# A change to a kernel

A Trainium2 kernel in raw Bass. Each change is traced through the code before it is run; then its result is given, and at the end why.

## The inputs

From the reference program:

~~~python
D_MODEL = 1024
BATCH = 1
SEQ = 1024
DEPTH = 2
DEC_BATCH = 8
DEC_SEQ = 8
PAST_LEN = 2048
PAGE_SIZE = 128
CONV_DIM = D_MODEL // 4
CONV_GROUPS = 4
CONV_W = 3
HG_WIDTH = D_MODEL // 4
HG_HEADS = 4
HG_DK = HG_WIDTH // HG_HEADS
HG_DV = HG_WIDTH // HG_HEADS
HG_CHUNK = 64
ATT_WIDTH = D_MODEL // 2
HEAD_DIM = 64
N_HEADS = ATT_WIDTH // HEAD_DIM
N_KV = 4
KV_WIDTH = N_KV * HEAD_DIM
IDX_HEADS = 8
IDX_DIM = 32
TOPK_MAX = 256
Q_BLOCK = 128
MIX_WIDTH = CONV_DIM + HG_WIDTH + ATT_WIDTH
N_MEM = 256
X_HEADS = 4
X_HEAD_DIM = 128
X_WIDTH = X_HEADS * X_HEAD_DIM
D_FF = 4 * D_MODEL
ROPE_THETA = 10000.0
LN_EPS = 1e-5
DN_ALPHA = (2 * DEPTH) ** 0.25
DN_BETA = (8 * DEPTH) ** -0.25
SPLIT_SIZES = (CONV_DIM, CONV_DIM, CONV_DIM, HG_WIDTH, HG_WIDTH, HG_WIDTH, HG_WIDTH,
               ATT_WIDTH, KV_WIDTH, KV_WIDTH, IDX_HEADS * IDX_DIM, IDX_DIM, IDX_HEADS)
SPLIT_POINTS = tuple(int(s) for s in np.cumsum(SPLIT_SIZES)[:-1])
N_IN = sum(SPLIT_SIZES)
F32 = jnp.float32
~~~

The reference program's inputs, by name, type and shape:

~~~text
x_prompt: float32 [1, 1024, 1024]
x_sample: float32 [8, 8, 1024]
cache_k: float32 [2, 160, 128, 4, 64]
cache_v: float32 [2, 160, 128, 4, 64]
cache_kidx: float32 [2, 160, 128, 32]
state_hgrn: float32 [2, 8, 4, 64, 64]
state_conv: float32 [2, 8, 2, 256]
cache_mem_k: float32 [2, 8, 256, 4, 128]
cache_mem_v: float32 [2, 8, 256, 4, 128]
page_table: int32 [8, 16]
mem_prompt: float32 [1, 256, 1024]
w_in: float32 [2, 1024, 3112]
w_conv: float32 [2, 3, 256]
hg_lb_logits: float32 [2, 256]
hg_norm: float32 [2, 256]
w_out: float32 [2, 1024, 1024]
ln1_g: float32 [2, 1024]
ln1_b: float32 [2, 1024]
w_xq: float32 [2, 1024, 512]
w_xk: float32 [2, 1024, 512]
w_xv: float32 [2, 1024, 512]
w_xo: float32 [2, 512, 1024]
ln2_g: float32 [2, 1024]
ln2_b: float32 [2, 1024]
w_up: float32 [2, 1024, 4096]
w_down: float32 [2, 4096, 1024]
ln3_g: float32 [2, 1024]
ln3_b: float32 [2, 1024]
~~~

## The kernel

This version passes the check below. Parts that the changes do not touch are left out, as marked.

~~~python
from contextlib import ExitStack, contextmanager
import concourse.bass as bass
from concourse import mybir
F32 = mybir.dt.float32
F32R = mybir.dt.float32r
BF16 = mybir.dt.bfloat16
U8 = mybir.dt.uint8
I32 = mybir.dt.int32
ALU = mybir.AluOpType
ACT = mybir.ActivationFunctionType
AX = mybir.AxisListType.X
P = 128
D = 1024
# ... lines 14 to 17 left out
TOK = SEQ + NS
NT = SEQ // P + 1
KC = D // P
PAST, PAGE = 2048, 128
NPG = PAST // PAGE
# ... lines 23 to 27 left out
DFF = 4 * D
# ... lines 29 to 52 left out
for _name, _w in (("X", NT * D), ("A", KC * TOK), ("W", 8192), ("S", 4224 + LS), ("M", 2304 + SW),
# ... lines 54 to 57 left out
NHEAD = OFF["W"]
RR = OFF["S"]
# ... lines 60 to 70 left out
def rows(t):
    return P if t < NT - 1 else NS
def build(nc, i, o):
    ctx = ExitStack()
    with ctx:
# ... lines 76 to 79 left out
        msk = ctx.enter_context(nc.sbuf_tensor("msk", [P, NMASK], U8))
        par = ctx.enter_context(nc.sbuf_tensor("par", [P, NPAR], F32))
        small = ctx.enter_context(nc.sbuf_tensor("small", [P, 192], F32))
        pages = ctx.enter_context(nc.sbuf_tensor("pages", [1, DB * NPG], I32))
        krow = ctx.enter_context(nc.sbuf_tensor("kidx_rows", [P, 2 * NPG + 1], I32))
        kvrow = ctx.enter_context(nc.sbuf_tensor("kv_rows", [P, DB * NPG], I32))
        ps = ctx.enter_context(nc.psum_tensor("ps", [P, 8 * 512], F32))
        sems, stacks, rest = [], [ctx], {}
        s_kit = ctx.enter_context(nc.semaphore("cached_kidx"))
        s_kvp = [ctx.enter_context(nc.semaphore(f"kv_gathered{n}")) for n in range(3)]
# ... lines 90 to 122 left out
        eps_t = small[:, 8:9]
        w_idx = small[:, 16:16 + NT * IH].rearrange("p (t h) -> p t h", t=NT)
        stat = small[:, 96:192]
# ... lines 126 to 128 left out
        with nc.Block() as block:
            @block.sync
            def _(sp):
# ... lines 132 to 138 left out
                sp.dma_start(stat[:, 0:4], i["lb_logits"]).then_inc(s_lb, 16)
                sp.dma_start(at("X", 0, NT, D)[:, 0:NT - 1, :], i["x_prompt"][0].rearrange("(t p) d -> p t d", p=P)
                             ).then_inc(s_x0, 16)
                sp.dma_start(at("X", 0, NT, D)[0:NS, NT - 1, :], i["x_sample"].rearrange("b t d -> (b t) d")
# ... lines 143 to 146 left out
            def _(dve):
                ch = Chain(dve, chd)
                l0, l1 = stat[:, 0:2], stat[:, 2:4]
                dve.memset(eps_t, EPS)
# ... lines 151 to 156 left out
                ch(dve.tensor_tensor(stat[:, 4:6], l0, l1, ALU.max))
                ch.mark(dve.tensor_tensor(stat[:, 6:8], l0, stat[:, 4:6], ALU.subtract))
                dve.tensor_tensor(stat[:, 8:10], l1, stat[:, 4:6], ALU.subtract).then_inc(s_lb, 1)
                dve.wait_ge(s_lb, 18)
                ch(dve.tensor_tensor(stat[:, 10:12], stat[:, 6:8], stat[:, 8:10], ALU.add))
                ch(dve.reciprocal(stat[:, 12:14], stat[:, 10:12]))
                ch.mark(dve.tensor_tensor(stat[:, 14:16], stat[:, 6:8], stat[:, 12:14], ALU.mult))
                ch(dve.tensor_tensor(stat[:, 16:18], stat[:, 8:10], stat[:, 12:14], ALU.mult))
                ch.mark(dve.memset(lb_tab[:, 0, :], 0.0))
                ch(dve.tensor_tensor(stat[:, 18:20], stat[:, 14:16], stat[:, 16:18], ALU.add))
                ch(dve.tensor_tensor(lb_tab[:, 1, :], stat[:, 18:20], stat[:, 14:16], ALU.subtract))
# ... lines 168 to 179 left out
            def _(act):
                act.wait_ge(s_lb, 17)
                act.wait_ge(chd, 2)
                act.activation(stat[:, 6:10], stat[:, 6:10], ACT.Exp).then_inc(s_lb, 1)
# ... lines 184 to 198 left out
        env = dict(nc=nc, i=i, o=o, at=at, cs=cs, bank=bank, tcol=tcol, ps=ps, sem=sem, ident=ident, ident16=ident16,
                   start16=start16, spread=spread, causal=causal, own=own, lb_tab=lb_tab, lb=lb, oml=oml,
                   eps_t=eps_t, w_idx=w_idx, stat=stat, chd=chd, cha=cha, chp=chp, s_kit=s_kit, s_kvp=s_kvp, krow=krow[:, 0:2 * NPG], kvrow=kvrow, msk=msk, par=par, pages=pages)
# ... lines 202 to 216 left out
        with nc.Block() as block:
            @block.sync
            def _(sp):
                X = at("X", 0, NT, D)
                sp.dma_start(o["y_prompt"][0].rearrange("(t p) d -> p t d", p=P), X[:, 0:NT - 1, :]).then_inc(s_yo, 16)
                sp.dma_start(o["y_sample"].rearrange("b t d -> (b t) d"), X[0:NS, NT - 1, :]).then_inc(s_yo, 16)
# ... lines 223 to 232 left out
def topk(e, dve, ch):
# ... lines 234 to 237 left out
    cnt, other = e["stat"][:, 0:n], e["stat"][:, 8:8 + n]
    thr, miss = e["stat"][:, 16:16 + n], e["stat"][:, 24:24 + n]
    thr_i, miss_i = thr.bitcast(I32), miss.bitcast(I32)
    def count(op):
        for i in (n - 1, n - 2):
            off, w, moff = sel[i]
            ch.mark(dve.tensor_scalar(M16[:, moff:moff + w], S[:, off:off + w], thr[:, i:i + 1], None, op, ALU.add,
                                      accum_out=cnt[:, i:i + 1]))
        for i in range(n - 2):
            off, w, moff = sel[i]
            ch.mark(dve.tensor_scalar(M16[:, moff:moff + w], S[:, off:off + w], thr[:, i:i + 1], None, op, ALU.add,
                                      accum_out=cnt[:, i:i + 1]))
# ... lines 250 to 306 left out
def index_block(e):
    nc, i, o, at, bank, tcol, sem, layer = (e[k] for k in ("nc", "i", "o", "at", "bank", "tcol", "sem", "layer"))
    ident, w_idx, ps = e["ident"], e["w_idx"], e["ps"]
    X = at("X", 0, NT, D)
# ... lines 311 to 323 left out
    r, rs = at("X", 0, 2, 2048), at("X", 4096, 2, 1024)
# ... lines 325 to 341 left out
    with nc.Block() as block:
        @block.sync
        def _(sp):
# ... lines 345 to 347 left out
            sp.dma_start(o["y_prompt"][0].rearrange("(t p) d -> p t d", p=P), X[:, 0:NT - 1, :]).then_inc(s_xo, 16)
            sp.dma_start(o["y_sample"].rearrange("b t d -> (b t) d"), X[0:NS, NT - 1, :]).then_inc(s_xo, 16)
# ... lines 350 to 361 left out
        def _(pe):
            for t in range(NT):
                R = rows(t)
                for half in range(2):
# ... lines 366 to 368 left out
                    for c in range(4):
                        ins = pe.transpose(bank(g % 4)[:, c * P:c * P + R],
                                           X[0:R, t, (4 * half + c) * P:(4 * half + c + 1) * P], ident[0:R, 0:R])
# ... lines 372 to 595 left out
def mixer_block(e):
# ... lines 597 to 600 left out
    qT = at("X", 0, 4, TOK)
    kT = at("X", 4 * TOK, 2, TOK)
    V = at("X", 6 * TOK, NT, 256)
# ... lines 604 to 625 left out
    s_hz, s_ap, s_ad, s_kp, s_ke, s_pp, s_sv, s_op, s_oe = (sem(n) for n in (
# ... lines 627 to 637 left out
    YT = at("A", 0, KC, TOK)
# ... lines 639 to 643 left out
    def st(n):
# ... lines 645 to 674 left out
    for g, (ta, tb) in enumerate(HG_GROUPS):
        first, stride = (8 * g + 9, 2) if g < 2 else (8 * g + 8, 1)
        for k, t in enumerate(range(ta, tb)):
            for job, d in (("turn", 0), ("out", 1), ("norm", 2), ("unit", 3 if g == 2 else 4)):
# ... lines 679 to 681 left out
    with nc.Block() as block:
        @block.sync
        def _(sp):
# ... lines 685 to 719 left out
            sp.dma_start(lay(o["hgrn_prompt"], layer).rearrange("l b (c h) k v -> (h k) (l b c) v", c=2),
                         st(NT - 1)).then_inc(s_co, 16)
# ... lines 722 to 728 left out
        def _(pe):
# ... lines 730 to 780 left out
            def heads_att(t, lhs, rhs, c0, m):
                nonlocal na
                R = rows(t)
                if na >= 2:
                    pe.wait_ge(s_ad, na - 1)
# ... lines 786 to 804 left out
            def tile_out(t):
                R = rows(t)
                pe.wait_ge(s_ad, products_until(t // 3, 7))
# ... lines 808 to 817 left out
                for c in range(2):
                    if t < NT - 1:
                        for hh in range(2):
                            values(c, hh)
                        for hh in range(2):
                            part = slice(64 * hh, 64 * hh + 64)
                            ins = pe.matmul(bank(5 + hh)[part, c * P:c * P + R], st(t)[part, c, :],
# ... lines 825 to 868 left out
            for k in range(len(work)):
# ... lines 870 to 882 left out
                if k == len(slots):
                    pe.wait_ge(s_ad, na)
# ... lines 885 to 893 left out
        def _(act):
# ... lines 895 to 960 left out
            def o_copied(t):
                R = rows(t)
                act.wait_ge(s_op, t + 1)
                for hh in range(2):
                    part = slice(64 * hh, 64 * hh + 64)
                    src = bank(5 + hh, 256)[part].rearrange("p (c s) -> p c s", c=2)[:, :, 0:R]
                    ins = act.activation(QT[part, :, tcol(t)], src, ACT.Square)
# ... lines 968 to 971 left out
            def root(t):
# ... lines 973 to 976 left out
                act.activation(x, x, ACT.Exp, scale=-0.5).then_inc(s_n3, 1)
# ... lines 978 to 992 left out
        def _(pool):
# ... lines 994 to 1064 left out
            ch(pool.memset(st(0), 0.0))
# ... lines 1066 to 1108 left out
        def _(dve):
# ... lines 1110 to 1143 left out
            def keep_att(t, n):
# ... lines 1145 to 1157 left out
                dve.copy_predicated(second(out, m), second(q, m), second(src, m)).then_inc(s_ad, 1)
                na += 1
            def state(t):
                if t < NT - 1:
# ... lines 1162 to 1167 left out
                    for c in range(2):
                        ins = dve.scalar_tensor_tensor(st(t + 1)[:, c, :], st(t)[:, c, :],
# ... lines 1170 to 1187 left out
            def unit(t):
# ... lines 1189 to 1197 left out
            for k in range(len(work)):
# ... lines 1199 to 1223 left out
                for t in todo(k, "unit"):
                    unit(t)
            ch.wait()
            keep(e, ch, "dve")
def attend_block(e):
    nc, i, o, at, bank, tcol, sem, layer = (e[k] for k in ("nc", "i", "o", "at", "bank", "tcol", "sem", "layer"))
    ident, ident16 = e["ident"], e["ident16"]
    qT, kT, V = at("X", 0, 4, TOK), at("X", 4 * TOK, 2, TOK), at("X", 6 * TOK, NT, 256)
    YT = at("A", 0, KC, TOK)
    M16 = at("M", 0, 2304 + SW).bitcast(BF16)
    KV = [[at(*x, NPG // 2, 512) for x in half] for half in (
        (("W", 0), ("W", 4096)), (("C", 0), ("C", 4096)), (("X", 0), ("S", 0)))]
# ... lines 1236 to 1238 left out
    stat = e["stat"]
    NM = stat[:, 0:12].rearrange("p (n h c) -> p n h c", n=3, h=2)
    RS, RI = stat[:, 12:18].rearrange("p (n h) -> p n h", n=3), stat[:, 18:24].rearrange("p (n h) -> p n h", n=3)
    ZM, ZN, ZS, ZI = stat[:, 24:29], stat[:, 29:30], stat[:, 30:31], stat[:, 32:34]
# ... lines 1243 to 1270 left out
    with nc.Block() as block:
# ... lines 1272 to 1412 left out
        def _(act):
            def exp(n, hh):
# ... lines 1415 to 1419 left out
                act.activation(x, x, ACT.Exp, bias=NM[:, n % 3, hh, last:last + 1], scale=-1.0,
                               accum_out=RS[:, n % 3, hh:hh + 1]).then_inc(s_ex, 1)
# ... lines 1422 to 1444 left out
            for bp in range(DB // 2):
                act.wait_ge(s_zm, bp + 1)
                act.activation(PS, PS, ACT.Exp, bias=ZN, scale=-1.0, accum_out=ZS).then_inc(s_ze, 1)
# ... lines 1448 to 1455 left out
        def _(dve):
# ... lines 1457 to 1468 left out
                n, a, b = chunks[ci]
                t, c = units[n]
                k = ci - of_unit[n][0]
                m0 = t * (t + 1) // 2 * P
                dve.wait_ge(s_ss, ci + 1)
                if k == 0 and n >= 3:
                    dve.wait_ge(s_tg, groups_of[n - 3][-1] + 1)
                if k:
                    dve.wait_ge(s_tt, 2 * ci)
                for hh in range(2):
                    dve.tensor_tensor_reduce(Pb[:, n % 3, hh, a:b], bank(2 * (ci % 2) + hh, b - a), M16[:, m0 + a:m0 + b],
                                             1.0, NM[:, n % 3, hh, k - 1:k] if k else 3e38, ALU.add, ALU.min,
                                             NM[:, n % 3, hh, k:k + 1]).then_inc(s_tt, 1)
            def scale(n, hh):
                W = (units[n][0] + 1) * P
                x, ri = Pb[:, n % 3, hh, 0:W], RI[:, n % 3, hh:hh + 1]
                dve.wait_ge(s_ex, 2 * n + hh + 1)
                ch(dve.reciprocal(ri, RS[:, n % 3, hh:hh + 1]))
                dve.tensor_scalar(x, x, ri, None, ALU.mult).then_inc(s_sc, 1)
            for n in range(2):
                for ci in of_unit[n]:
                    masked(ci)
            scale(0, 0)
            scale(0, 1)
            for n in range(NU):
                ahead = list(of_unit[n + 2]) if n + 2 < NU else []
                for hh in range(2):
                    for ci in ahead[hh:hh + 1]:
                        masked(ci)
                    if n + 1 < NU:
                        scale(n + 1, hh)
            def sample_keep(bp):
                if bp == 0:
                    dve.wait_ge(s_tg, NG)
                else:
                    dve.wait_ge(s_zt, 5 * bp)
                for k in range(5):
                    a, m = 512 * k, 5 * bp + k
                    b = min(a + 512, LS)
                    dve.wait_ge(s_zs, m + 1)
                    dve.tensor_scalar(PS[:, a:b], bank(m % 4, b - a), 0.0, None, ALU.add, ALU.min,
                                      accum_out=ZM[:, k:k + 1]).then_inc(s_zd, 1)
                dve.wait_ge(s_zd, 5 * bp + 5)
                dve.tensor_reduce(ZN, ZM, AX, ALU.min).then_inc(s_zm, 1)
            def sample_out(bp):
                for k in range(2):
                    part = slice(64 * k, 64 * k + 64)
                    for b2 in range(2):
                        dve.wait_ge(s_zw, bp + 1)
                        src = bank(6 + bp % 2)[part, P:2 * P].rearrange("p (b r k g s) -> p b r k g s", b=2, r=2, k=2, g=2)
                        s0 = SEQ + (2 * bp + b2) * DT
                        ins = dve.tensor_copy(YT[part, 4:8, s0:s0 + DT].rearrange("p (r g) s -> p r g s", r=2),
                                              src[:, b2, :, k, :, :])
                        if (k, b2) != (1, 1):
                            ch.mark(ins)
                ins.then_inc(s_zo, 1)
            sample_keep(0)
            for bp in range(DB // 2):
                for g in (1, 3):
                    dve.wait_ge(s_zt, 5 * bp + g + 1)
                    if bp and g == 1:
                        dve.wait_ge(s_zp, 2 * bp)
                    dve.tensor_copy(PTS[:, 4 * g:4 * g + 4, :].rearrange("p a b -> p (a b)"),
                                    bank(4 + (5 * bp + g) % 2)).then_inc(s_zcd, 1)
                dve.wait_ge(s_ze, bp + 1)
                ch(dve.reciprocal(ZI[:, bp % 2:bp % 2 + 1], ZS))
                dve.wait_ge(s_zp, 2 * bp + 2)
                if bp >= 2:
                    dve.wait_ge(s_zw, bp - 1)
                dve.tensor_scalar(YR[:, bp % 2, :], bank(6 + bp % 2, P), ZI[:, bp % 2:bp % 2 + 1], None, ALU.mult
                                  ).then_inc(s_zv, 1)
                if bp + 1 < DB // 2:
                    sample_keep(bp + 1)
                sample_out(bp)
            dve.wait_ge(s_zo, DB // 2)
            keep(e, ch, "dve")
class Norm:
    def __init__(self, e, name, X, lnt):
        self.e, self.X, self.g, self.b = e, X, lnt[:, 0:D], lnt[:, D:2 * D]
        sem = e["sem"]
# ... lines 1549 to 1593 stand in the diff
        ch(dve.scalar_tensor_tensor(a, r, v, r, ALU.mult, ALU.mult))
        ch(dve.tensor_scalar(a, a, -0.5, 1.5, ALU.mult, ALU.add))
        ch(dve.tensor_tensor(b, r, a, ALU.mult))
        x = self.X[0:R, t, :]
        dve.tensor_scalar(x, x, self.mv[0:R, 4 * k:4 * k + 1], b, ALU.subtract, ALU.mult).then_inc(self.unit, 1)
    def pool(self, ch, pool, t):
        R = rows(t)
        x = self.X[0:R, t, :]
        if t == 0:
            pool.wait_ge(self.in_, 32)
        pool.wait_ge(self.unit, t + 1)
        ch(pool.tensor_tensor(x, x, self.g[0:R], ALU.mult))
        pool.tensor_tensor(x, x, self.b[0:R], ALU.add).then_inc(self.ready, 1)
def out_block(e):
    nc, i, o, at, bank, tcol, sem, layer = (e[k] for k in ("nc", "i", "o", "at", "bank", "tcol", "sem", "layer"))
    ident, ps = e["ident"], e["ps"]
    X, YT = at("X", 0, NT, D), at("A", 0, KC, TOK)
    WO = at("W", 0, KC, D)
    MV, MKT = at(RR, 0, 2, 512), at(RR, 1024, XH, NMEM)
    MK = at(RR, 2048, 2, 512)
    MT = at(RR, 3072, KC, NMEM)
    WK, WV = at(RR, 5120, KC, 512), at(RR, 9216, KC, 512)
    ln = Norm(e, "ln1", X, at(RR, 13312, 2 * D))
    s_m = [sem(f"mem_in{n}") for n in range(3)]
    s_wo, s_xi = [sem(f"w_out{n}") for n in range(2)], [sem(f"x_back{n}") for n in range(2)]
    s_mp, s_me, s_mt, s_mte, s_mo = (sem(n) for n in ("mem_done", "mem_copied", "mem_turned", "mem_turn_copied", "mem_out"))
    s_op, s_oa, s_ht, s_he = (sem(n) for n in ("out_done", "out_added", "h_turned", "h_copied"))
    with nc.Block() as block:
        @block.sync
        def _(sp):
            w = lambda n: lay(i[n], layer).rearrange("l (k p) n -> p (l k) n", p=P)
            sp.dma_start(WO[:, 0:4, :], w("w_out")[:, 0:4, :]).then_inc(s_wo[0], 16)
            heads = lay(i["w_out"], layer)[:, 512:].rearrange("l (c h g d) n -> h g d (l c) n", c=2, h=2, g=2)
            for h in range(2):
                for g in range(2):
                    sp.dma_start(WO[64 * h:64 * h + 64, 4 + g:8:2, :], heads[h, g]).then_inc(s_wo[1], 16)
            sp.dma_start(X[:, 0:NT - 1, :], o["y_prompt"][0].rearrange("(t p) d -> p t d", p=P)).then_inc(s_xi[0], 16)
            sp.dma_start(X[0:NS, NT - 1, :], o["y_sample"].rearrange("b t d -> (b t) d")).then_inc(s_xi[1], 16)
            ln.load(sp, 0, layer)
            sp.dma_start(MT, i["memT"].rearrange("(k p) m -> p k m", p=P)).then_inc(s_m[0], 16)
            sp.dma_start(WK, w("w_xk")).then_inc(s_m[1], 16)
            sp.dma_start(WV, w("w_xv")).then_inc(s_m[2], 16)
            sp.wait_ge(s_me, 4)
            sp.dma_start(lay(o["mem_k"], layer).rearrange("l b (m p) d -> p (l b m) d", p=P), MK).then_inc(s_mo, 16)
            sp.dma_start(lay(o["mem_v"], layer).rearrange("l b (m p) d -> p (l b m) d", p=P), MV).then_inc(s_mo, 16)
            sp.wait_ge(s_mo, 32)
        @block.tensor
        def _(pe):
            def memory(n):
                w = (WK, WV)[n // 2]
                if n % 2 == 0:
                    pe.wait_ge(s_m[1 + n // 2], 16)
                for k in range(KC):
                    ins = pe.matmul(bank((6, 7, 2, 3)[n]), MT[:, k, (n % 2) * P:(n % 2 + 1) * P], w[:, k, :],
                                    start=(k == 0), stop=(k == KC - 1))
                ins.then_inc(s_mp, 1)
            def turn(t):
                R = rows(t)
                pe.wait_ge(ln.ready, t + 1)
                if t:
                    pe.wait_ge(s_he, 2 * t)
                for half in range(2):
                    for c in range(4):
                        k = 4 * half + c
                        ins = pe.transpose(bank(4 + half)[:, c * P:c * P + R], X[0:R, t, k * P:(k + 1) * P],
                                           ident[0:R, 0:R])
                    ins.then_inc(s_ht, 1)
            for t in range(NT):
                R = rows(t)
                if t >= 2:
                    pe.wait_ge(s_oa, t - 1)
                for k in range(KC):
                    if t == 0 and k % 4 == 0:
                        pe.wait_ge(s_wo[k // 4], (16, 64)[k // 4])
                    for a in range(2):
                        ins = pe.matmul(bank(2 * (t % 2) + a)[0:R, :], YT[:, k, tcol(t)], WO[:, k, 512 * a:512 * a + 512],
                                        start=(k == 0), stop=(k == KC - 1))
                ins.then_inc(s_op, 1)
                if t >= 2:
                    turn(t - 2)
# ... lines 1674 to 1687 left out
        def _(act):
# ... lines 1689 to 1698 left out
            for t in range(NT):
                ln.act(act, ch, t)
# ... lines 1701 to 1714 left out
        def _(pool):
            ch = chains(e, pool, "pool")
            for t in range(NT):
                ln.pool(ch, pool, t)
            keep(e, ch, "pool")
        @block.vector
        def _(dve):
# ... lines 1722 to 1725 left out
            for t in range(NT + 1):
                if t < NT:
                    R = rows(t)
                    dve.wait_ge(s_op, t + 1)
                    ins = dve.scalar_tensor_tensor(X[0:R, t, :], X[0:R, t, :], ALPHA,
# ... lines 1731 to 1733 left out
                    ln.stats(ch, dve, t)
                if t:
                    ln.unit_rows(ch, dve, t - 1)
            keep(e, ch, "dve")
def cross_block(e):
    nc, i, o, at, bank, tcol, sem, layer = (e[k] for k in ("nc", "i", "o", "at", "bank", "tcol", "sem", "layer"))
    ident, ps = e["ident"], e["ps"]
    X, HT = at("X", 0, NT, D), at("A", 0, KC, TOK)
    WQ, WO = at("W", 0, KC, 512), at("W", 4096, 4, D)
# ... lines 1743 to 1751 left out
    ln = Norm(e, "ln2", X, at(RR, r0 + 9728, 2 * D))
    NM, RS, RI = e["stat"][:, 0:8], e["stat"][:, 8:16], e["stat"][:, 16:24]
# ... lines 1754 to 1759 left out
    with nc.Block() as block:
        @block.sync
        def _(sp):
            sp.dma_start(WQ, lay(i["w_xq"], layer).rearrange("l (k p) n -> p (l k) n", p=P)).then_inc(s_wq, 16)
            sp.dma_start(WO, lay(i["w_xo"], layer).rearrange("l (k p) n -> p (l k) n", p=P)).then_inc(s_wo, 16)
            ln.load(sp, 2, layer)
# ... lines 1766 to 1781 left out
        def _(pe):
# ... lines 1783 to 1810 left out
            def turn(t):
                R = rows(t)
                pe.wait_ge(ln.ready, t + 1)
                for half in range(2):
                    if 2 * t + half >= 1:
                        pe.wait_ge(s_he, 2 * t + half)
                    for c in range(4):
                        k = 4 * half + c
                        ins = pe.transpose(bank(7)[:, c * P:c * P + R], X[0:R, t, k * P:(k + 1) * P], ident[0:R, 0:R])
# ... lines 1820 to 1873 left out
        def _(act):
# ... lines 1875 to 1879 left out
            def exp(t):
# ... lines 1881 to 1884 left out
                for h in range(XH):
                    ins = act.activation(Pb[0:R, k, h * NMEM:(h + 1) * NMEM], ps[0:R, h * NMEM:(h + 1) * NMEM],
                                         ACT.Exp, bias=NM[0:R, 4 * k + h:4 * k + h + 1],
                                         accum_out=RS[0:R, 4 * k + h:4 * k + h + 1])
                ins.then_inc(s_ex, 1)
            def hcopy(t):
                for half in range(2):
                    act.wait_ge(s_ht, 2 * t + half + 1)
                    act.copy(HT[:, 4 * half:4 * half + 4, tcol(t)],
                             bank(7).rearrange("p (c s) -> p c s", c=4)[:, :, 0:rows(t)]).then_inc(s_he, 1)
            exp(0)
            for t in range(NT + 3):
                if t < NT:
                    R = rows(t)
                    if t + 1 < NT:
                        exp(t + 1)
                    act.wait_ge(s_tp, t + 1)
                    if t:
                        act.wait_ge(s_pv, t)
                    act.copy(PT[:, :, 0:R], ps[:, 1024:2048].rearrange("p (n s) -> p n s", n=8)[:, :, 0:R]
                             ).then_inc(s_te, 1)
                    if t < NT - 1:
                        act.wait_ge(s_pv, t + 1)
                    else:
                        act.wait_ge(s_vb, DB)
                    if t:
                        act.wait_ge(s_xp, t)
                    act.copy(OT[:, :, 0:R], bank(4).rearrange("p (h s) -> p h s", h=XH)[:, :, 0:R]).then_inc(s_pe, 1)
                if 2 <= t < NT + 2:
                    ln.act(act, ch, t - 2)
                if t >= 3:
                    hcopy(t - 3)
            keep(e, ch, "act")
        @block.gpsimd
        def _(pool):
            ch = chains(e, pool, "pool")
            ch(pool.memset(at(RR, r0, DB * XH * NS), 0.0))
            pool.wait_ge(s_qe, XH)
            for b in range(DB):
                c = slice(b * DT, (b + 1) * DT)
                ch.mark(pool.tensor_copy(QM[:, b, :, c], QX[:, :, SEQ + b * DT:SEQ + (b + 1) * DT]))
            ch.wait()
            pool.engine_nop().then_inc(s_qm, 1)
            for t in range(NT):
                ln.pool(ch, pool, t)
            keep(e, ch, "pool")
        @block.vector
        def _(dve):
            ch = chains(e, dve, "dve")
            def rowmax(t):
                R, k = rows(t), t % 2
                if t < NT - 1:
                    dve.wait_ge(s_sp, t + 1)
                else:
                    dve.wait_ge(s_sb, DB)
                if t >= 2:
                    dve.wait_ge(s_ex, t - 1)
                dve.tensor_reduce(NM[0:R, 4 * k:4 * k + 4], ps[0:R, 0:1024].rearrange("p (h m) -> p h m", h=XH), AX,
                                  ALU.max, negate=True).then_inc(s_mx, 1)
            def scale(t):
                R, k = rows(t), t % 2
                dve.wait_ge(s_ex, t + 1)
                ch(dve.reciprocal(RI[0:R, 4 * k:4 * k + 4], RS[0:R, 4 * k:4 * k + 4]))
                p = Pb[0:R, k, :].rearrange("p (h m) -> p h m", h=XH)
                dve.tensor_tensor(p, p, RI[0:R, 4 * k:4 * k + 4].unsqueeze(2).broadcast_to([R, XH, NMEM]),
                                  ALU.mult).then_inc(s_pn, 1)
            rowmax(0)
            scale(0)
            for t in range(NT + 2):
                if t + 1 < NT:
                    rowmax(t + 1)
                    scale(t + 1)
                if 1 <= t <= NT:
                    R = rows(t - 1)
                    dve.wait_ge(s_xp, t)
                    dve.scalar_tensor_tensor(X[0:R, t - 1, :], X[0:R, t - 1, :], ALPHA, ps[0:R, 2560:3584],
                                             ALU.mult, ALU.add).then_inc(s_xa, 1)
                    dve.wait_ge(s_xa, t)
                    ln.stats(ch, dve, t - 1)
                if t >= 2:
                    ln.unit_rows(ch, dve, t - 2)
            keep(e, ch, "dve")
FFC = 2
FFG = DFF // (FFC * P)
# ... lines 1969 to 1974 stand in the diff
    ps = e["ps"]
    X, HT = at("X", 0, NT, D), at("A", 0, KC, TOK)
    WU = [at(NHEAD, 0, KC, FFC * P), at("A", 0, KC, FFC * P)]
    WD = at("A", 2048, FFC, D)
    SQ = [at("A", 4096, TOK), at(NHEAD, 2048, TOK)]
    ln = Norm(e, "ln3", X, at("A", 4096 + TOK, 2 * D))
    parts, n = [], 0
    for c, w in ((KC, TOK), (FFC, TOK), (FFC, D), (KC, P)):
        parts.append([e["parts"][:, n + k * c * w:n + (k + 1) * c * w].rearrange("p (a b) -> p a b", a=c)
                      for k in range(2)])
        n += 2 * c * w
    (HH, HL), (UH, UL), (DH, DL), (WH, WL) = parts
    s_wu, s_wd = [sem(f"w_up{n}") for n in range(2)], sem("w_down")
    s_th, s_tl, s_hi, s_uh, s_dhi, s_dl = (sem(n) for n in (
        "h_high", "h_low", "w_up_high", "w_up_low", "w_down_high", "w_down_low"))
    s_ub, s_rl, s_sq, s_qh, s_ql, s_dn, s_ad = (sem(n) for n in (
        "up_halves", "up_relu", "u_squared", "u_high", "u_low", "down_done", "down_added"))
    UB0, DN0, AD0 = 2, 1, 2
    with nc.Block() as block:
        @block.sync
        def _(sp):
            wu = lay(i["w_up"], layer).rearrange("l (k p) n -> p (l k) n", p=P)
            wd = lay(i["w_down"], layer).rearrange("l (k p) n -> p (l k) n", p=P)
            def up_in(g, n):
                sp.dma_start(WU[n], wu[:, :, bass.ds(g * (FFC * P), FFC * P)]).then_inc(s_wu[n], 16)
            def down_in(g):
                sp.dma_start(WD, wd[:, bass.ds(g * FFC, FFC), :]).then_inc(s_wd, 16)
            up_in(0, 0)
            sp.wait_ge(s_tl, KC)
            down_in(0)
            ln.load(sp, 4, layer)
            up_in(1, 1)
            with sp.Fori(0, FFG // 2 - 1) as g2:
                for n in range(2):
                    sp.wait_ge(s_uh, g2 * (4 * FFC) + (n + 1) * (2 * FFC))
                    sp.nop()
                    up_in(g2 * 2 + (n + 2), n)
                    sp.wait_ge(s_dl, g2 * (2 * FFC) + (n + 1) * FFC)
                    sp.nop()
                    down_in(g2 * 2 + (n + 1))
            sp.wait_ge(s_dl, (FFG - 1) * FFC)
            down_in(FFG - 1)
        @block.tensor
        def _(pe):
            with pe.Fori(0, FFG // 2) as g2:
                for n in range(2):
                    for c in range(FFC):
                        if c == 0:
                            pe.wait_ge(s_ad, g2 * (2 * NT) + (n * NT + AD0 - 1))
                        for half in range(2):
                            pe.wait_ge(s_uh, g2 * (4 * FFC) + (2 * (FFC * n + c) + half + 1))
                            if n == 0 and c == 0:
                                pe.wait_ge(s_tl, 4 * (half + 1))
                            for k in range(4 * half, 4 * half + 4):
                                for w, h in ((WH, HH), (WH, HL), (WL, HH)):
                                    for b, (x, y) in enumerate(SEG):
                                        ins = pe.matmul(bank(3 * c + b, y - x), w[:, k, :], h[:, k, x:y],
                                                        start=(k == 0 and h is HH and w is WH),
                                                        stop=(k == KC - 1 and w is WL))
                            ins.then_inc(s_ub, 1)
                    pe.wait_ge(s_dl, g2 * (2 * FFC) + (n + 1) * FFC)
                    def down(t, c):
                        R, b0 = rows(t), (6, 0)[t % 2]
                        for u, d in ((UH, DH), (UH, DL), (UL, DH)):
                            for a in range(2):
                                ins = pe.matmul(bank(b0 + a)[0:R, :], u[:, c, tcol(t)],
                                                d[:, c, 512 * a:512 * a + 512],
                                                start=(c == 0 and u is UH and d is DH),
                                                stop=(c == FFC - 1 and u is UL))
                        return ins
                    pe.wait_ge(s_ql, g2 * (6 * FFC) + (3 * (FFC * n + 1)))
                    pe.wait_ge(s_ad, g2 * (2 * NT) + (n * NT + AD0))
                    down(0, 0)
                    down(1, 0)
                    for t in range(NT):
                        if t % 3 == 0:
                            pe.wait_ge(s_ql, g2 * (6 * FFC) + (3 * (FFC * n + FFC - 1) + t // 3 + 1))
                        if t >= 2:
                            pe.wait_ge(s_ad, g2 * (2 * NT) + (n * NT + t - 1 + AD0))
                            down(t, 0)
                        down(t, 1).then_inc(s_dn, 1)
        @block.scalar
        def _(act):
            ch = chains(e, act, "act")
            for k in range(KC):
                act.copy(HH[:, k, :], HT[:, k, :]).then_inc(s_th, 1)
            with act.Fori(0, FFG // 2) as g2:
                for n in range(2):
                    def up_high(c, half):
                        act.wait_ge(s_ub, g2 * (4 * FFC) + (2 * (FFC * n + c) + half - 1 + UB0))
                        ks = slice(4 * half, 4 * half + 4)
                        act.copy(WH[:, ks, :], WU[n][:, ks, c * P:(c + 1) * P]).then_inc(s_hi, 1)
                    def down_high(c):
                        act.copy(DH[:, c, :], WD[:, c, :]).then_inc(s_dhi, 1)
                    act.wait_ge(s_wu[n], g2 * 16 + 16)
                    up_high(0, 0)
                    up_high(0, 1)
                    act.wait_ge(s_wd, g2 * 32 + 16 * (n + 1))
                    act.wait_ge(s_dn, g2 * (2 * NT) + (n * NT + DN0))
                    down_high(0)
                    up_high(1, 0)
                    down_high(1)
                    up_high(1, 1)
                    for c in range(FFC):
                        def square_high(b):
                            x, y = SEG[b]
                            act.wait_ge(s_sq, g2 * (6 * FFC) + (3 * (FFC * n + c) + b + 1))
                            act.copy(UH[:, c, x:y], SQ[c][:, x:y]).then_inc(s_qh, 1)
                        act.wait_ge(s_ub, g2 * (4 * FFC) + (2 * (FFC * n + c) + 2 + UB0))
                        for b, (x, y) in enumerate(SEG):
                            act.activation(SQ[c][:, x:y], bank(3 * c + b, y - x), ACT.Relu).then_inc(s_rl, 1)
                            if b:
# ... lines 2087 to 2097 stand in the diff
            ch = chains(e, pool, "pool")
            with pool.Fori(0, FFG // 2) as g2:
                for n in range(2):
                    def up_low(c, half):
                        pool.wait_ge(s_hi, g2 * (4 * FFC) + (2 * (FFC * n + c) + half + 1))
                        ks = slice(4 * half, 4 * half + 4)
                        pool.tensor_tensor(WL[:, ks, :], WU[n][:, ks, c * P:(c + 1) * P], WH[:, ks, :], ALU.subtract
                                           ).then_inc(s_uh, 1)
                    def down_low(c):
                        pool.wait_ge(s_dhi, g2 * (2 * FFC) + (FFC * n + c + 1))
                        pool.tensor_tensor(DL[:, c, :], WD[:, c, :], DH[:, c, :], ALU.subtract).then_inc(s_dl, 1)
                    up_low(0, 0)
                    up_low(0, 1)
                    down_low(0)
                    up_low(1, 0)
                    down_low(1)
                    up_low(1, 1)
            for t in LN3_POOL:
                ln.pool(ch, pool, t)
            keep(e, ch, "pool")
        @block.vector
        def _(dve):
            ch = chains(e, dve, "dve")
            dve.engine_nop().then_inc(s_ub, UB0)
            dve.engine_nop().then_inc(s_dn, DN0)
            dve.engine_nop().then_inc(s_ad, AD0)
            for k in range(KC):
                dve.wait_ge(s_th, k + 1)
                dve.tensor_tensor(HL[:, k, :], HT[:, k, :], HH[:, k, :], ALU.subtract).then_inc(s_tl, 1)
            for t in range(NT):
                R = rows(t)
                ch.mark(dve.tensor_scalar(X[0:R, t, :], X[0:R, t, :], ALPHA, None, ALU.mult))
            ch.wait()
            def group(g2, n, last):
                dve.wait_ge(s_ad, g2 * (2 * NT) + (n * NT + AD0))
                for c in range(FFC):
                    def low(b):
                        x, y = SEG[b]
                        dve.wait_ge(s_qh, g2 * (6 * FFC) + (3 * (FFC * n + c) + b + 1))
                        dve.tensor_tensor(UL[:, c, x:y], SQ[c][:, x:y], UH[:, c, x:y], ALU.subtract
                                          ).then_inc(s_ql, 1)
                    for b, (x, y) in enumerate(SEG):
                        z = SQ[c][:, x:y]
                        dve.wait_ge(s_rl, g2 * (6 * FFC) + (3 * (FFC * n + c) + b + 1))
                        dve.tensor_tensor(z, z, z, ALU.mult).then_inc(s_sq, 1)
                        if b:
                            low(b - 1)
                    low(2)
                for t in range(NT):
                    R = rows(t)
                    dve.wait_ge(s_dn, g2 * (2 * NT) + (n * NT + t + 1 + DN0))
# ... lines 2149 to 2163 stand in the diff
                    ln.pool(ch, dve, t)
            keep(e, ch, "dve")
def constants():
    import numpy as np
    f4 = np.float32
    c = np.zeros((P, NCST), f4)
    def put(name, x):
        a, b = CST[name]
        c[:x.shape[0], a:b] = x.reshape(x.shape[0], b - a)
    put("ident", np.eye(P, dtype=f4))
    pos = np.zeros((P, NT), np.int64)
    for t in range(NT - 1):
        pos[:, t] = t * P + np.arange(P)
    pos[:NS, NT - 1] = PAST + np.arange(NS) % DT
    for n, half in ((64, 32), (32, 16)):
        inv = (f4(10000.0) ** (-np.arange(half, dtype=f4) / f4(half))).astype(f4)
        ang = pos.astype(f4)[:, :, None] * inv
        co, si = np.cos(ang).astype(f4), np.sin(ang).astype(f4)
        put(f"cos{n}", np.concatenate([co, co], -1))
        put(f"sin{n}", np.concatenate([-si, si], -1))
    a = np.arange(P)
    put("causal", np.where(a[None] <= a[:, None], 0.0, NEG).astype(f4))
    b = np.arange(NS)
    put("own", np.where((b[None] // DT == b[:, None] // DT) & (b[None] <= b[:, None]), 0.0, NEG).astype(f4))
    put("heads", (a[None] // 64 == a[:, None] // 64).astype(f4))
    put("batch", (b[:, None] // DT == np.arange(DB)[None]).astype(f4))
    c16 = np.zeros((P, NCST16), f4)
    c16[:, 0:P] = np.eye(P)
    start = np.ones(TOK)
    start[0:SEQ:P] = 0
    start[SEQ::DT] = 0
    c16[:, P:P + TOK] = start
    col = np.arange(P)
    for bp in range(4):
        c16[:NS, P + TOK + bp * P:P + TOK + (bp + 1) * P] = (
            b[:, None] == (2 * bp + col // 64)[None] * DT + (col % DT)[None])
    m = np.zeros((P, NMASK), f4)
    m[:, 0:P] = np.eye(P)
    for n, s in enumerate(LEVELS):
        m[:, (n + 1) * P:(n + 2) * P] = ((a[:, None] // (2 * s) == a[None] // (2 * s)) & (a[:, None] % (2 * s) < s)
                                         & (a[None] % (2 * s) >= s))
    return c, c16, m
_OUTS = [("y_prompt", (1, SEQ, D)), ("y_sample", (DB, DT, D)),
         ("k_prompt", (DEPTH, 1, SEQ, 256)), ("v_prompt", (DEPTH, 1, SEQ, 256)), ("kidx_prompt", (DEPTH, 1, SEQ, ID)),
         ("k_sample", (DEPTH, DB, DT, 256)), ("v_sample", (DEPTH, DB, DT, 256)), ("kidx_sample", (DEPTH, DB, DT, ID)),
         ("hgrn_prompt", (DEPTH, 1, 4, 64, 64)), ("hgrn_sample", (DEPTH, DB, 4, 64, 64)),
         ("conv_prompt", (DEPTH, P, 4)), ("conv_sample", (DEPTH, P, 2 * DB * 2)),
         ("mem_k", (DEPTH, 1, NMEM, 512)), ("mem_v", (DEPTH, 1, NMEM, 512))]
def kernel(**inputs):
    import numpy as np
    import concourse.bacc as bacc
    from concourse.bass_utils import run_bass_kernel_spmd
    x = {k: np.asarray(v) for k, v in inputs.items()}
    f4 = np.float32
    chunks = lambda a: np.moveaxis(a.reshape(*a.shape[:-1], 2, P), -1, 1)
    cst, cst16, masks = constants()
    par = np.concatenate([chunks(x["w_conv"]).reshape(DEPTH, P, 6), chunks(x["hg_norm"]).reshape(DEPTH, P, 2),
                          np.transpose(x["state_conv"].reshape(DEPTH, DB, 2, 2, P), (0, 4, 3, 1, 2)).reshape(DEPTH, P, 32)],
                         axis=2)
    arrays = {
        "x_prompt": x["x_prompt"], "x_sample": x["x_sample"],
        "w_in": x["w_in"], "w_out": x["w_out"], "w_xq": x["w_xq"], "w_xk": x["w_xk"], "w_xv": x["w_xv"],
        "w_xo": x["w_xo"], "w_up": x["w_up"], "w_down": x["w_down"],
        "kidxT": np.swapaxes(x["cache_kidx"].reshape(DEPTH * NPHYS, PAGE, ID), 1, 2),
        "kv": np.concatenate([
            np.moveaxis(x["cache_k"].reshape(DEPTH * NPHYS, PAGE, 2, P), 1, 3).swapaxes(1, 2).reshape(DEPTH * NPHYS, P, 256),
            x["cache_v"].reshape(DEPTH * NPHYS, PAGE, NKV * HD)], axis=2),
        "state_hgrn": x["state_hgrn"],
        "mem_kT": np.transpose(x["cache_mem_k"], (0, 1, 3, 4, 2)),
        "mem_v": x["cache_mem_v"].reshape(DEPTH, DB, NMEM, XH * XD),
        "memT": x["mem_prompt"][0].T,
        "page_table": x["page_table"].reshape(1, DB * NPG),
        "params": par,
        "lb_logits": np.transpose(x["hg_lb_logits"].reshape(DEPTH, 2, P), (2, 0, 1)).reshape(P, 4),
        "ln": np.stack([x[k] for k in ("ln1_g", "ln1_b", "ln2_g", "ln2_b", "ln3_g", "ln3_b")], axis=1),
        "cst": cst, "cst_narrow": np.concatenate([cst16, masks], axis=1),
    }
    arrays = {k: np.ascontiguousarray(v) for k, v in arrays.items()}
    nc = bacc.Bacc("TRN2", target_bir_lowering=False, num_devices=1)
    ins = {k: nc.dram_tensor("in_" + k, v.shape, mybir.dt.from_np(v.dtype), kind="ExternalInput").ap()
# ... lines 2244 to 2255 left out
~~~

## The check

Each version is built for the chip and then run in the instruction-level simulator with its race detector on. The run must end, and the outputs must be finite and agree with the reference within bounds. A version can fail by a data race, a semaphore race, a deadlock, NaN or inf, wrong values, a read of memory that it has not written, or a refusal by the build. The simulator fills memory that was never written with NaN and refuses most reads of bytes that still belong to an earlier tile.

## Change 1, to the kernel above

~~~diff
--- before.py
+++ after.py
@@ -1549,45 +1549,55 @@
         self.in_, self.var, self.root, self.unit, self.ready, self.shift = (
             sem(name + x) for x in ("_params", "_var", "_root", "_unit", "_ready", "_shift"))
         self.st = e["stat"][:, 40:64].rearrange("p (a b) -> p a b", a=2)
-        self.mv = e["stat"][:, 64:72]
-        self.rt = e["stat"][:, 72:80]
+        self.mv = e["stat"][:, 64:80]
+        self.rt = e["stat"][:, 80:96]
     def load(self, sp, n, layer):
         sp.dma_start(self.g, lay(self.e["i"]["ln"], layer)[:, n, :].broadcast_to([P, D])).then_inc(self.in_, 16)
         sp.dma_start(self.b, lay(self.e["i"]["ln"], layer)[:, n + 1, :].broadcast_to([P, D])).then_inc(self.in_, 16)
     def stats(self, ch, dve, t):
-        R, k = rows(t), t % 2
+        R, k, j = rows(t), t % 4, t % 2
         for a in range(2):
-            ins = dve.bn_stats(self.st[0:R, k, 6 * a:6 * a + 6], self.X[0:R, t, 512 * a:512 * a + 512])
+            ins = dve.bn_stats(self.st[0:R, j, 6 * a:6 * a + 6], self.X[0:R, t, 512 * a:512 * a + 512])
             ch.mark(ins)
         ch.wait()
         mv = self.mv[0:R, 4 * k:4 * k + 4]
-        ch(dve.bn_aggr(mv[:, 0:2], self.st[0:R, k, :]))
+        ch(dve.bn_aggr(mv[:, 0:2], self.st[0:R, j, :]))
         dve.tensor_scalar(mv[:, 2:3], mv[:, 1:2], EPS, None, ALU.add).then_inc(self.var, 1)
-    def act(self, act, ch, t):
-        R, k = rows(t), t % 2
-        act.wait_ge(self.var, t + 1)
+    def stats_act(self, act, ch, t, junk):
+        R, k = rows(t), t % 4
+        x, mv, rt = self.X[0:R, t, :], self.mv[0:R, 4 * k:4 * k + 4], self.rt[0:R, 4 * k:4 * k + 4]
+        ch(act.activation(junk[0:R], x, ACT.Identity, accum_out=rt[:, 0:1]))
+        ch(act.activation(mv[:, 0:1], rt[:, 0:1], ACT.Identity, scale=1.0 / D))
+        ch(act.activation(junk[0:R], x, ACT.Square, bias=mv[:, 0:1], scale=-1.0, accum_out=rt[:, 1:2]))
+        ch(act.activation(mv[:, 2:3], rt[:, 1:2], ACT.Identity, bias=self.e["eps_t"][0:R], scale=1.0 / D))
+    def act(self, act, ch, t, n=None):
+        R, k = rows(t), t % 4
+        if n is None:
+            act.wait_ge(self.var, t + 1)
+        elif n:
+            act.wait_ge(self.var, n)
         ch(act.activation(self.rt[0:R, 4 * k:4 * k + 1], self.mv[0:R, 4 * k + 2:4 * k + 3], ACT.Ln))
         act.activation(self.rt[0:R, 4 * k + 1:4 * k + 2], self.rt[0:R, 4 * k:4 * k + 1], ACT.Exp,
                        scale=-0.5).then_inc(self.root, 1)
     def unit_shift(self, ch, dve, t):
-        R, k = rows(t), t % 2
+        R, k = rows(t), t % 4
         v, r = self.mv[0:R, 4 * k + 2:4 * k + 3], self.rt[0:R, 4 * k + 1:4 * k + 2]
         a, b = self.rt[0:R, 4 * k + 2:4 * k + 3], self.rt[0:R, 4 * k + 3:4 * k + 4]
         dve.wait_ge(self.root, t + 1)
-        if t >= 2:
-            dve.wait_ge(self.unit, t - 1)
+        if t >= 4:
+            dve.wait_ge(self.unit, t - 3)
         ch(dve.scalar_tensor_tensor(a, r, v, r, ALU.mult, ALU.mult))
         ch(dve.tensor_scalar(a, a, -0.5, 1.5, ALU.mult, ALU.add))
         ch(dve.tensor_tensor(b, r, a, ALU.mult))
         dve.scalar_tensor_tensor(a, self.mv[0:R, 4 * k:4 * k + 1], -1.0, b, ALU.mult, ALU.mult).then_inc(self.shift, 1)
     def unit_act(self, act, t):
-        R, k = rows(t), t % 2
+        R, k = rows(t), t % 4
         x = self.X[0:R, t, :]
         act.wait_ge(self.shift, t + 1)
         act.activation(x, x, ACT.Identity, bias=self.rt[0:R, 4 * k + 2:4 * k + 3],
                        scale=self.rt[0:R, 4 * k + 3:4 * k + 4]).then_inc(self.unit, 1)
     def unit_rows(self, ch, dve, t):
-        R, k = rows(t), t % 2
+        R, k = rows(t), t % 4
         v, r = self.mv[0:R, 4 * k + 2:4 * k + 3], self.rt[0:R, 4 * k + 1:4 * k + 2]
         a, b = self.rt[0:R, 4 * k + 2:4 * k + 3], self.rt[0:R, 4 * k + 3:4 * k + 4]
         dve.wait_ge(self.root, t + 1)
@@ -1969,6 +1979,7 @@
 FFN_RAW = KC * FFC * P + TOK
 FFN_PARTS = 2 * (KC * TOK + FFC * TOK + FFC * D + KC * P)
 LN3_POOL = [0, 1, 2, 3, 4, 6]
+LN3_ACT = [1, 3, 5, 7, 8]
 SEG = [(0, 384), (384, 768), (768, TOK)]
 def ffn_block(e):
     nc, i, o, at, bank, tcol, sem, layer = (e[k] for k in ("nc", "i", "o", "at", "bank", "tcol", "sem", "layer"))
@@ -2087,11 +2098,14 @@
                                 square_high(b - 1)
                         square_high(2)
             act.preload_act_table_set("natural_log_exp_and_others")
-            for t in range(NT + 1):
+            for t in range(NT + 2):
                 if t < NT:
-                    ln.act(act, ch, t)
-                if t:
-                    ln.unit_act(act, t - 1)
+                    if t in LN3_ACT:
+                        act.wait_ge(s_ad, (FFG - 1) * NT + t + 1 + AD0)
+                        ln.stats_act(act, ch, t, WU[0][:, 0:4, :].rearrange("p a b -> p (a b)"))
+                    ln.act(act, ch, t, 0 if t in LN3_ACT else sum(x not in LN3_ACT for x in range(t + 1)))
+                if t >= 2:
+                    ln.unit_act(act, t - 2)
             keep(e, ch, "act")
         @block.gpsimd
         def _(pool):
@@ -2149,15 +2163,17 @@
                     b0 = (6, 0)[t % 2] * 512
                     dve.tensor_tensor(X[0:R, t, :], X[0:R, t, :], ps[0:R, b0:b0 + 1024], ALU.add).then_inc(s_ad, 1)
                     if last:
-                        dve.wait_ge(s_ad, (FFG - 1) * NT + t + 1 + AD0)
-                        ln.stats(ch, dve, t)
-                        if t:
-                            ln.unit_shift(ch, dve, t - 1)
+                        if t not in LN3_ACT:
+                            dve.wait_ge(s_ad, (FFG - 1) * NT + t + 1 + AD0)
+                            ln.stats(ch, dve, t)
+                        if t >= 2:
+                            ln.unit_shift(ch, dve, t - 2)
             with dve.Fori(0, FFG // 2 - 1) as g2:
                 for n in range(2):
                     group(g2, n, False)
             group(FFG // 2 - 1, 0, False)
             group(FFG // 2 - 1, 1, True)
+            ln.unit_shift(ch, dve, NT - 2)
             ln.unit_shift(ch, dve, NT - 1)
             for t in range(NT):
                 if t not in LN3_POOL:
~~~

### Trace

1. The hunks in order.
- `self.mv` becomes stat 64:80 and `self.rt` becomes stat 80:96 (four slots of four columns each).
- `stats` uses `k = t % 4` for mv and `j = t % 2` for st.
- New `stats_act` runs on ScalarE: it writes junk, rt[0:1], mv[0:1], rt[1:2] and mv[2:3].
- `act` takes `n`, a different count for the `var` wait.
- `unit_shift`, `unit_act` and `unit_rows` use `t % 4`; the `unit` wait becomes `t >= 4`, `t - 3`.
- New `LN3_ACT = [1, 3, 5, 7, 8]`.
- The ffn scalar tail loops over NT + 2 and delays `unit_act` to t - 2. It uses `WU[0][:, 0:4, :]` as junk and waits on `s_ad`.
- The ffn vector tail skips stats for LN3_ACT, delays `unit_shift` to t - 2, and adds `unit_shift(NT - 2)`.

2. Stat columns. `stat = small[:, 96:192]` has 96 columns, so rt at 80:96 ends exactly at the limit. st is 40:64 and mv is 64:80, so nothing overlaps inside Norm. Slot 3 of rt is columns 92:96. The printed cross block uses 0:24, attend up to 34 and topk up to 32. Whether an omitted line keeps a value in 80:96 across blocks is not visible. `eps_t` is small 8:9, outside stat; `w_idx` is small 16:88.

3. ln1 and ln2 with four slots. In out_block, DVE runs stats(t), then unit_rows(t-1); ACT runs `act` with n=None and waits var >= t + 1.
- At t=5, k=1: stats(5) writes mv 4:8 of the 16 columns. The earlier owner is tile 1. Its Ln read precedes root 2, for which unit_rows(1) waited on DVE.
- ACT's Ln for tile 5 writes rt slot 1. unit_rows(1) consumed r in ops passed to `ch`, before stats(5) issued the var that ACT waits on.
- The last unit_rows op reads mean and b. Its slot is rewritten only by much later DVE instructions, with completion waits between.
- st slot j: bn_aggr(t-2) is inside `ch(...)`, hence finished before bn_stats(t).

These paths close.

4. Var counts in ln3. `stats` increments var on DVE for t = 0, 2, 4, 6 only, giving 1, 2, 3, 4. The waits are n = 1, 2, 3, 4 at those t. For 1, 3, 5, 7, 8 n is 0, so neither branch waits; the producer is `stats_act` on the same engine, and its last op is in `ch(...)`, so mv[2:3] has landed before Ln reads it. No wait asks for 5 or more, so the smaller total does not hang anything.

5. Is X[t] complete when ACT reads it? `act.wait_ge(s_ad, (FFG - 1) * NT + t + 1 + AD0)`: FFG = 4096/256 = 16. s_ad starts at 2 and gains 9 per group. Before the last group it is 2 + 135 = 137; tile 1 asks for 139, which is the second add. Tile 8 asks for 146, the final value. All increments come from DVE, first its `engine_nop` and then its adds, in its in-order queue, attached to the instructions, so the wait has one meaning.

6. The junk buffer. `WU = [at(NHEAD, 0, KC, FFC * P), ...]` is 2048 columns; `[:, 0:4, :]` is 4 * 256 = 1024 contiguous columns and matches X's row of 1024. SQ[1] starts at column 2048, so there is no overlap.
- Is WU[0] still needed? The SP loop has g2 = 0..6; at g2=6, n=0 it loads group 14 into WU[0], then group 15 into WU[1]. No later load targets WU[0].
- Pool's last read is up_low(1,1) of group 14. For group 15, PE waits `s_uh` values that Pool only reaches after those reads, then increments s_ub, which ACT waits on before its Relus. Pool's reads are therefore ordered before the junk writes.
- ACT's own group-14 copies signalled s_hi, which Pool waited for, so they finished too.
- Junk is written twice per tile, each in `ch(...)`, so the writes are ordered.

The printed SP and Pool code in this block starts no other transfer into W. The junk use closes.

7. Operands and arithmetic in stats_act. Every operand is SBUF, fp32, with partitions 0:R on both sides. `accum_out` must hold the row sum alone. The Trainium skill says the accumulator output adds the results along the free dimension. The cross block also uses it on reused RS slots with no clearing before it.
- mean = sum * 1/1024, into mv[0:1].
- Square computes (scale*x + bias)^2 = (mean - x)^2, and its sum goes to rt[1:2].
- mv[2:3] = sum/1024 + eps, matching the DVE form var + EPS.

mv[1:2] is unwritten for ACT tiles; unit_shift reads only mv[0:1] and mv[2:3]. `eps_t` is memset at the start and travels in env. Are Square and Identity available beside Ln and Exp? The ScalarE skill page says a back-end pass puts a load before an activation that needs one, and lists identity as filler in every set. A missing Square would then cost time, not values.

8. Slot reuse by ACT in ln3. stats_act(5) writes mv and rt slot 1, owned by tile 1. ACT ran unit_act(1) at its iteration 3, after shift >= 2, the completion of unit_shift(1)'s last op. All DVE reads of slot 1 are done. For t=8, slot 0, unit_act(4) ran at iteration 6 after shift >= 5, so DVE's writes and reads for tile 4 are finished. unit_act's reads of rt[2:4] do not meet rt[0:2].

9. Slot reuse by DVE. stats(4) writes mv slot 0 at DVE iteration 4. unit_shift(0) waited root 1 at iteration 2, so ACT's Ln read of mv is over. DVE's own final read of mean was two iterations earlier, followed by adds, stats(2) or chained ops. unit_shift(4) writes a, b of slot 0 after `unit >= 1`, i.e. unit_act(0) done. unit_shift(8) waits unit >= 5: unit_act(4) done. The count is exact.

10. Does the longer skew deadlock?
- DVE t=2: add 2, stats(2), unit_shift(0) waits root 1; ACT gives it from var 1 alone.
- ACT t=2: act(2) needs var 2, issued before unit_shift(0) on DVE; then unit_act(0) needs shift 1, given.
- DVE t=6: unit_shift(4) needs root 5 and unit 1. ACT reaches act(4) after unit_act(1), which needs shift 2, issued at DVE t=3.
- DVE t=8: unit_shift(6) needs root 7 and unit 3; unit_act(2) was at ACT t=4.
- Afterwards unit_shift(7) needs root 8 and unit 4; unit_shift(8) needs root 9 and unit 5. ACT t=8 runs act(8) before unit_act(6), then unit_act(7) and unit_act(8) at t=9, 10.

Shift totals 9: 0..6 in the loop, 7 and 8 after it. PE's wait on s_ad depends on adds, which precede each shift. No cycle.

11. X ordering. unit_act(t) overwrites X[t]. For even t up to 6, bn_stats reads precede var. For the others ACT's reads are in `ch(...)`. Pool and DVE then wait `unit` >= t + 1, and unit still rises in tile order on ACT. Root also rises in tile order, so mixed sources do not mislabel a count.

12. Weighing. No fault is found. The riskiest new access is the junk write into WU[0], closed by Pool's in-order s_uh, PE's wait for group 15 and ACT's s_ub wait. Residual doubt lies in omitted users of stat 80:96 and the omitted sem helper. The forecast is that the version passes.

Verdict before the run: it passes the check (chance of passing: 90 in 100).

### Result

The version passed the check.

## Why change 1 passed

A near version failed with a semaphore race:

~~~text
SemaphoreRace: DVE (I-11488) increments semaphore 199:ln3_var from 2 to 3 and is not ordered after Activation (I-11046)'s wait for it >= 2, which can be met by Activation (I-11044) (incremented it to 2) and also by this update: on hardware the wait may pass after either.
~~~

From that version to this one:

~~~diff
--- before.py
+++ after.py
@@ -1570,9 +1570,11 @@
         ch(act.activation(mv[:, 0:1], rt[:, 0:1], ACT.Identity, scale=1.0 / D))
         ch(act.activation(junk[0:R], x, ACT.Square, bias=mv[:, 0:1], scale=-1.0, accum_out=rt[:, 1:2]))
-        act.activation(mv[:, 2:3], rt[:, 1:2], ACT.Identity, bias=self.e["eps_t"][0:R], scale=1.0 / D
-                       ).then_inc(self.var, 1)
-    def act(self, act, ch, t):
+        ch(act.activation(mv[:, 2:3], rt[:, 1:2], ACT.Identity, bias=self.e["eps_t"][0:R], scale=1.0 / D))
+    def act(self, act, ch, t, n=None):
         R, k = rows(t), t % 4
-        act.wait_ge(self.var, t + 1)
+        if n is None:
+            act.wait_ge(self.var, t + 1)
+        elif n:
+            act.wait_ge(self.var, n)
         ch(act.activation(self.rt[0:R, 4 * k:4 * k + 1], self.mv[0:R, 4 * k + 2:4 * k + 3], ACT.Ln))
         act.activation(self.rt[0:R, 4 * k + 1:4 * k + 2], self.rt[0:R, 4 * k:4 * k + 1], ACT.Exp,
@@ -2102,5 +2104,5 @@
                         act.wait_ge(s_ad, (FFG - 1) * NT + t + 1 + AD0)
                         ln.stats_act(act, ch, t, WU[0][:, 0:4, :].rearrange("p a b -> p (a b)"))
-                    ln.act(act, ch, t)
+                    ln.act(act, ch, t, 0 if t in LN3_ACT else sum(x not in LN3_ACT for x in range(t + 1)))
                 if t >= 2:
                     ln.unit_act(act, t - 2)
~~~

The place most likely to break was `ln3_var` once ScalarE computes some tiles' statistics itself. In the near version the last line of `stats_act` carried `.then_inc(self.var, 1)` while DVE's `stats` incremented the same semaphore, and `act` always waited for `t + 1`. For tile 1 that wait is `>= 2`. The message names Activation (I-11044) raising the count to 2 and DVE (I-11488) raising it from 2 to 3, unordered with the wait of Activation (I-11046). DVE's increment is likely that of tile 2. If it arrived before ScalarE's own, the wait would be met while `mv[:, 2:3]` might not have landed for the Ln.

Here the ScalarE increment is gone, so DVE alone raises the count, at tiles 0, 2, 4 and 6. `sum(x not in LN3_ACT for x in range(t + 1))` gives 1, 2, 3, 4 there, each met by one increment. Tiles in `LN3_ACT` pass `n=0` and skip the wait; `ch(...)` around the last Identity orders it before the Ln. The rule, that a wait must not be meetable by alternative unordered increments, comes from the message. ln1 and ln2 keep `t + 1`, as DVE produces every tile there.

The trace in hindsight. The forecast was right. Step 4 decided it: the increments 1 to 4 come only from DVE, and the tiles of `LN3_ACT` rely on `ch(...)`. That is precisely the line the near version lacked, although step 12 ranks the junk write as riskier. Recounted: `s_ad` 137, 139 and 146, junk width 4 * 256 = 1024, shift total 7 + 2 = 9, and stat 80:96 ending at 96 all hold. One detail of step 9 is false: `stats(2)` does not follow DVE's final read of tile 0's mean, because `unit_shift(0)` runs after it, as step 10 says. What follows that read before `stats(4)` rewrites the slot is the adds of tiles 3 and 4, the chained ops of `unit_shift(1)`, and the `bn_stats` of tile 4 with `ch.wait()`, so the conclusion of step 9 stands. Step 2 and the closing doubt of step 12 rested on left-out users of stat 80:96 and on the omitted `sem` helper; the pass settles both for the simulator only. The chip was not run.

To carry over. When part of a per-tile statistic moves to a second engine, check that each increment which a wait does not count is ordered after that wait or after the increments it counts, recount each wait over the tiles that still raise the semaphore, and check that the moved tiles still get a same-engine completion wait before the result is read.
